# A change to a kernel

A Trainium2 kernel in Tile. Each change is traced through the code before it is run; then its result is given, and at the end why.

## The inputs

From the reference program:

~~~python
D_MODEL = 1024
BATCH = 1
SEQ = 512
DEPTH = 1
MEM_LEN = 256
RET_HEADS = 4
RET_HEAD_DIM = 128
RET_WIDTH = RET_HEADS * RET_HEAD_DIM
DIFF_HEADS = 4
DIFF_HALF_DIM = 64
DIFF_V_DIM = 2 * DIFF_HALF_DIM
DIFF_WIDTH = DIFF_HEADS * DIFF_V_DIM
MIX_WIDTH = RET_WIDTH + DIFF_WIDTH
IN_COLS = 4 * RET_WIDTH + 3 * DIFF_WIDTH
MEM_HEADS = 4
MEM_HEAD_DIM = D_MODEL // MEM_HEADS
D_FF = 2816
CHUNK = 128
Q_BLOCK = 128
EPS = 1e-6
NEG_BIG = -1e30
NEG_INF = -1e30
BIG = 1e30
NSA_HEADS = 16
NSA_GROUPS = 4
NSA_HPG = NSA_HEADS // NSA_GROUPS
NSA_DH = 64
NSA_SCALE = NSA_DH ** -0.5
CMP_BLOCK = 32
CMP_STRIDE = 16
CMP_HIDDEN = 128
SEL_BLOCK = 64
SEL_TOPK = 16
N_LOCAL_FORCED = 2
WINDOW = 512
SEL_QBLOCK = 32
WIN_QBLOCK = 128
ML_HEADS = 4
ML_DH = 128
ML_CHUNK = 64
CONV_WIDTH = 4
MEM_DH = 128
MEM_SCALE = MEM_DH ** -0.5
D_FF_2 = -(-8 * D_MODEL // (3 * 256)) * 256
N_BRANCH = 3
NSA_Q = NSA_HEADS * NSA_DH
NSA_KV = NSA_GROUPS * NSA_DH
ML_W = ML_HEADS * ML_DH
def setup_inputs(seed=0):
    out = dict(first_inputs(seed))
    for name, value in second_inputs(seed + 1).items():
        if name != "x":
            out[name + "_2"] = value
    return out
def setup_inputs(seed=0):
    import zlib
    import numpy as np
    out = dict(_drawn_inputs(seed))
    spreads = {}
    factors = {'norm_ffn1': 3.304,
     'ret_norm': 5.545,
     'diff_q_norm': 4.184,
     'diff_k_norm': 4.155,
     'diff_norm': 3.497,
     'norm_mem_q': 8.0,
     'norm_mem_kv': 8.0,
     'mem_q_norm': 8.0,
     'mem_k_norm': 8.0,
     'norm_ffn2': 6.054,
     'cmp_pe_k_2': 64.0,
     'ml_conv_b_2': 28.545,
     'g_mem_2': 5.377,
     'cmp_w1_k_2': 5.018,
     'cmp_w2_k_2': 5.064,
     'cmp_pe_v_2': 8.0,
     'ml_head_g_2': 8.0}
    for name, (base, spread) in spreads.items():
        noise = np.random.default_rng([zlib.crc32(name.encode()), seed]).standard_normal(out[name].shape)
        drawn = base * np.exp(spread * noise) if base else spread * noise
        out[name] = __import__('jax').numpy.asarray(drawn.astype(out[name].dtype))
    for name, factor in factors.items():
        out[name] = (out[name] * factor).astype(out[name].dtype)
    return out
~~~

## The kernel

This version passes the check below. Parts that the changes do not touch are left out, as marked.

~~~python
import math
from contextlib import ExitStack
import concourse.bass as bass
import concourse.tile as tile
from concourse import mybir
from concourse._compat import with_exitstack
F32 = mybir.dt.float32
F32R = mybir.dt.float32r
BF16 = mybir.dt.bfloat16
AF = mybir.ActivationFunctionType
ALU = mybir.AluOpType
AX = mybir.AxisListType
P = 128
S = 512
NT = S // P
D = 1024
KD = D // P
FF = 2816
NF = FF // P
EPS = 1e-6
GAINS = ["norm_ffn1", "norm_mix", "norm_mem_q", "norm_mem_kv", "norm_ffn2", "norm_out",
         "g_pre_mix_2", "g_mem_2", "g_post_mix_2", "g_pre_ffn_2", "g_post_ffn_2"]
# ... lines 23 to 26 left out
class Ctx:
    def __init__(self, ctx, tc, aps):
        self.tc = tc
        self.nc = tc.nc
        self.a = aps
# ... lines 32 to 39 stand in the diff
        self.hv = None
        self.qv = None
    def nm(self, s):
        self.n += 1
        return f"{s}_{self.n}"
    def q(self, shape, dt=F32):
        return self.qp.tile(shape, dt, tag="q", name=self.nm("q"))
    def b(self, shape=(P, 512), dt=F32):
        return self.bp.tile(list(shape), dt, tag="b", name=self.nm("b"))
    def half(self, dt=F32):
        if self.hv is None or self.hv[1] != dt:
            self.hv = (self.q([P, 2, 512], dt), dt)
            return self.hv[0][:, 0, :]
        t = self.hv[0][:, 1, :]
        self.hv = None
        return t
# ... lines 56 to 69 left out
    def ps(self, shape=(P, 512)):
        return self.psp.tile(list(shape), F32, tag="ps", name=self.nm("ps"))
    def copy_hi(self, out, in_, gain=None):
        if gain is None:
            return self.nc.scalar.copy(out, in_)
        return self.nc.scalar.mul(out, in_, gain)
    def lo(self, out, in_, hi, gain=None):
        if gain is None:
            return self.nc.vector.tensor_sub(out, in_, hi.bitcast(F32))
        return self.nc.vector.scalar_tensor_tensor(out, in_, gain, hi.bitcast(F32), op0=ALU.mult, op1=ALU.subtract)
    def split(self, hi, lo, in_, gain=None, pin=False):
        a = self.copy_hi(hi, in_, gain)
        b = self.lo(lo, in_, hi, gain)
# ... lines 83 to 98 stand in the diff
        self.order = []
        self.raw = {}
        self.hl = {}
# ... lines 102 to 110 stand in the diff
            n = 1
            for v in src.shape[1:]:
                n *= v
# ... lines 114 to 126 stand in the diff
                h = k.q([P, n], F32R)
                l = k.q([P, n], F32R)
                k.split(h, l, t)
                self.hl[self.ns] = (h, l)
            else:
                self.hl[self.ns] = (t, None)
# ... lines 133 to 138 stand in the diff
        for n in range(2):
# ... lines 140 to 146 stand in the diff
                k.nc.sync.dma_start(x[d], xT[d])
            for n in range(2):
                k.nc.sync.dma_start(raw[n][:, c], self.order[n][1][:, c])
            if d == 0:
                k.nc.sync.dma_start(gains, k.a["gains"])
            else:
                k.nc.sync.dma_start(x[d], xT[d])
            k.nc.sync.dma_start(x[d + 1], xT[d + 1])
# ... lines 155 to 162 stand in the diff
        self.n += 1
        return r
class Norm:
    def __init__(self, k, cols=S, scale=None):
        self.k, self.cols, self.scale = k, cols, scale
        self.acc = k.b([P, cols])
        self.first = True
    def add_fast(self, x):
        k = self.k
        t = self.acc if self.first else k.b([P, self.cols])
        k.nc.scalar.activation(t, x, AF.Square)
        if not self.first:
            k.nc.vector.tensor_add(self.acc, self.acc, t)
        self.first = False
    def add(self, x, gain=None):
        k = self.k
        t = self.acc if self.first else k.b([P, self.cols])
        if gain is None:
            k.nc.gpsimd.tensor_tensor(t, x, x, op=ALU.mult)
        else:
            k.nc.scalar.activation(t, x, AF.Square, scale=gain)
        if not self.first:
            k.nc.gpsimd.tensor_tensor(self.acc, self.acc, t, op=ALU.add)
        self.first = False
    def sums(self):
        k = self.k
        nt = self.cols // P
        p = k.ps([P, nt])
        for t in range(nt):
            k.mm(p[:, t : t + 1], self.acc[:, t * P : (t + 1) * P], k.ones[:, 0:1], True, True)
        return p
    def finish(self, out_t=None, out_b=None):
        k = self.k
        nt = self.cols // P
        p = self.sums()
        v = k.small([P, nt], "nv")
        k.nc.vector.tensor_scalar(v, p, 1.0 / D, EPS, op0=ALU.mult, op1=ALU.add)
        r = k.small([P, nt], "nr") if out_t is None else out_t
        k.rsqrt(r, v)
        return lambda: k.bcast(r, nt, out_b)
# ... lines 203 to 205 left out
def _bcast(k, r, nt, out=None):
    dg = k.b([P, nt, P])
    for t in range(nt):
        k.nc.vector.tensor_scalar(dg[:, t, :], k.ident, r[:, t : t + 1], None, op0=ALU.mult)
    p = k.ps([P, nt * P])
    for t in range(nt):
        k.mm(p[:, t * P : (t + 1) * P], k.ones, dg[:, t, :], True, True)
    o = k.b([P, nt * P]) if out is None else out
    k.nc.scalar.copy(o, p)
    return o
Ctx.rsqrt = _rsqrt
Ctx.bcast = _bcast
# ... lines 218 to 268 stand in the diff
                w = k.W.next((key, d, f // 8))
            c = f % 8
            k.mm3(p, w[0][:, c * P : (c + 1) * P], w[1][:, c * P : (c + 1) * P],
                  g[f][:, 0, :], g[f][:, 1, :], f == 0, f == NF - 1)
        yield d, p
def next_x(k, x, xs, d, gain, norm, pin=False):
    t = k.q([P, 2, S], F32R)
# ... lines 276 to 281 stand in the diff
        debt += c * rate
        while debt > 0 and fill is not None:
            f = next(fill, None)
            if f is None:
                fill = None
# ... lines 287 to 292 stand in the diff
        nonlocal first
        if first is not None:
            r = first()
            first = r if callable(r) else None
    def flush():
        while pend:
            pend.pop(0)()
    for si, (kind, key, take) in enumerate(specs):
        if kind == "T":
            w = k.W.next(key)
            n = xs[0].shape[-1]
            p = k.ps([P, n])
            for kk in range(KD):
                k.mm3(p, w[0][:, kk * P : (kk + 1) * P], w[1][:, kk * P : (kk + 1) * P],
                      xs[kk][:, 0, :], xs[kk][:, 1, :], kk == 0, kk == KD - 1)
                if si == 1 and kk in (1, 4):
# ... lines 309 to 313 left out
        else:
            n = xs[0].shape[-1] // P
            ps = [k.ps() for _ in range(n)]
            for s in range(4):
                w = k.W.next(key + (s,))
                for j in range(2):
                    kk = 2 * s + j
# ... lines 321 to 344 left out
class Mixer:
    def __init__(self, k):
        self.k = k
    def order(self, W, a):
# ... lines 349 to 372 left out
    def head_specs(self, rt):
# ... lines 374 to 376 left out
        def norm(lst):
            def take(p, t):
                z = k.b()
                nc.scalar.mul(z, p, rt[:, t : t + 1])
                sq = k.b()
                head_norm(k, z, z, 64, 8, sq)
                lst.append(z)
            return take
        def vals(lst):
            def take(p, t):
                if t % 2 == 0:
                    lst.append(k.q([P, 2, 512]))
                nc.scalar.mul(lst[-1][:, t % 2, :], p, rt[:, t : t + 1])
            return take
        return norm(self.qz), norm(self.kz), vals(self.v), vals(self.rv)
    def q_stack(self):
        k, nc = self.k, self.k.nc
        self.Q = []
        for h in range(4):
# ... lines 396 to 399 left out
            g0, g1 = self.qg[0:64], self.qg[64:128]
# ... lines 401 to 423 left out
    def attention(self, cat):
# ... lines 425 to 487 left out
        steps = [(h, i) for h in range(4) for i in range(NT)]
# ... lines 489 to 511 left out
    def ret_specs(self, rb):
        k, nc = self.k, self.k.nc
        self.rq, self.rk, self.rg = [], [], []
        def tr(lst):
            def take(p):
                t = k.half()
                nc.vector.tensor_mul(t, p, rb)
                lst.append(t)
            return take
        def gate(p):
# ... lines 522 to 588 left out
class Memory:
    M = 256
    def __init__(self, k, src, gain):
        nc = k.nc
        self.k = k
        self.xs, self.norm = [], None
        self.rt = None
        norm = Norm(k, self.M)
        for d in range(0, KD, 2):
            raw = k.b([P, 2, self.M])
# ... lines 599 to 604 left out
        self.norm = norm
    def finish(self, tag):
        k = self.k
        self.rt = k.const([P, 2], "rt_" + tag)
        self.rb = k.b([P, self.M])
        return self.norm.finish(self.rt, self.rb)
class MemAttn:
    def __init__(self, k):
        self.k = k
        self.kz = [[], []]
        self.K, self.V = [], {}
# ... lines 616 to 624 left out
    def kv(self, mem):
        k, nc = self.k, self.k.nc
        def keys(c):
            def take(p, t):
                z = k.b()
                nc.scalar.mul(z, p, mem.rt[:, t : t + 1])
                sq = k.b()
                head_norm(k, z, z, 256, 2, sq)
                self.kz[c].append(z)
            return take
        def vals(c):
            def take(p, t):
                v = k.q([P, 2, 512], F32R)
                k.split(v[:, 0, :], v[:, 1, :], p, mem.rt[:, t : t + 1])
                self.V[t, c] = v
# ... lines 640 to 661 left out
    def queries(self, c, rt):
        k, nc = self.k, self.k.nc
        self.qz = getattr(self, "qz", {})
        def take(p, t):
            z = k.half()
            nc.scalar.mul(z, p, rt[:, t : t + 1])
            sq = k.b()
            head_norm(k, z, z, 256, 2, sq)
            self.qz[c, t] = z
# ... lines 671 to 784 left out
class Mlstm:
    def __init__(self, k, rt, rb):
        self.k, self.rt, self.rb = k, rt, rb
        self.q, self.kk, self.v, self.o = [], [], [], []
        self.hg = k.const([P, 4], "hg")
        k.nc.vector.tensor_scalar(self.hg, k.vec["head_g"], 0.5, None, op0=ALU.mult)
    def conv(self, lst, base):
        k, nc = self.k, self.k.nc
        W = k.vec["conv_w"].rearrange("p (c j) -> p c j", j=4)
        def take(p):
            c = base + len(lst)
            z = k.b()
            nc.vector.tensor_mul(z, p, self.rb)
            y = k.half()
            nc.scalar.activation(y, z, AF.Identity, bias=k.vec["conv_b"][:, c : c + 1], scale=W[:, c, 3:4])
            for j in range(3):
                n = 3 - j
                nc.vector.scalar_tensor_tensor(y[:, n:], z[:, : S - n], W[:, c, j : j + 1], y[:, n:], op0=ALU.mult, op1=ALU.add)
            nc.scalar.activation(z, y, AF.Tanh, scale=0.5)
            nc.vector.scalar_tensor_tensor(y, z, 1.0, y, op0=ALU.add, op1=ALU.mult)
            lst.append(y)
# ... lines 806 to 817 left out
    def gates(self, p):
# ... lines 819 to 828 left out
        G = k.q([P, 2, S])
# ... lines 830 to 875 left out
    def core(self, y):
# ... lines 877 to 883 left out
        def A(h):
# ... lines 885 to 890 left out
            for j in range(NT):
                d = k.half()
                for i in range(j, NT):
                    src = dg[:, j, :] if i == j else pe[:, i * P : (i + 1) * P]
# ... lines 895 to 948 left out
def merge(k, b, xs, ys, rb, yd, prev):
# ... lines 950 to 955 left out
    for d in range(KD):
        w = k.W.next(("gm", b, d))
        p = k.ps()
        for kk in range(KD):
# ... lines 960 to 965 left out
        def gate(p=p, t=t):
# ... lines 967 to 971 left out
        for kk in range(n):
# ... lines 973 to 986 left out
def merge_last(k, ys, gd, prev, cat):
# ... lines 988 to 996 left out
    ps = {}
    def product(d, ks):
        if d not in ps:
            ps[d] = k.ps(), k.W.next(("proj", 0, d))
        p, w = ps[d]
        for kk in ks:
            k.mm3(p, w[0][:, kk * P : (kk + 1) * P], w[1][:, kk * P : (kk + 1) * P],
                  ys[kk][:, 0, :], ys[kk][:, 1, :], kk == 0, kk == n - 1)
# ... lines 1005 to 1020 left out
class Nsa:
# ... lines 1022 to 1028 left out
    def __init__(self, k, rt, rb):
        self.k, self.rt, self.rb = k, rt, rb
        self.V = [None] * NT
        self.Kg, self.Qg = {}, {}
        self.cz = {}
        self.at = (0, 0)
        self.done = 0
# ... lines 1036 to 1038 left out
    def take_v(self, p, t):
        k = self.k
        v = k.q([P, 2, 4, 2, 64], F32R)
        src = p.rearrange("p (b g d) -> p b g d", b=2, g=4)
# ... lines 1043 to 1046 left out
    def take_c(self, which, c):
        def take(p):
            k, nc = self.k, self.k.nc
            if c == 0:
                self.cz[which] = k.q([P, 4, 256])
            z = self.cz[which]
            for j in range(2):
                r = slice(64 * j, 64 * j + 64)
                for par in range(2):
                    nc.vector.tensor_mul(z[64 * par : 64 * par + 64, 2 * c + j, :], p[r, par::2], self.rb[r, par::2])
        return take
    def compress(self):
        k, nc = self.k, self.k.nc
        w1, acc = {}, {}
        for which in "kv":
# ... lines 1062 to 1064 left out
        for which in "kv":
            acc[which] = k.b([P, P])
            self.pe_sum(nc.gpsimd if which == "k" else nc.vector, which, w1[which], acc[which])
        for which in "kv":
# ... lines 1069 to 1074 left out
            pb = k.ps([P, 2])
# ... lines 1076 to 1105 left out
    def second(self, which, hid):
# ... lines 1107 to 1123 left out
    def take_k(self, g):
        def take(p):
            k, nc = self.k, self.k.nc
            z = k.b()
            nc.vector.tensor_mul(z, p, self.rb)
            kh = k.q([P, NT, 2, P], F32R)
            kl = k.q([P, NT, 2, P], F32R)
            for b in range(2):
                r, o = slice(64 * b, 64 * b + 64), slice(64 - 64 * b, 128 - 64 * b)
                v = z[r].rearrange("p (j t) -> p j t", j=NT)
                k.split(kh[r, :, b, :], kl[r, :, b, :], v)
                nc.gpsimd.tensor_copy(kh[o, :, b, :], kh[r, :, b, :].bitcast(F32))
                nc.gpsimd.tensor_copy(kl[o, :, b, :], kl[r, :, b, :].bitcast(F32))
            self.Kg[g] = (kh, kl)
        return take
    def take_q(self, g, c):
        def take(p):
# ... lines 1141 to 1203 left out
        self.gate = gq.rearrange("p t (h c) -> p t h c", c=3)
# ... lines 1205 to 1208 left out
    def attention(self, yd):
# ... lines 1210 to 1219 left out
        gate = self.gate
# ... lines 1221 to 1262 left out
        def out(g, i, o):
            t = k.b()
            nc.scalar.copy(t[0:64], o[64:128])
            y = ydst[g]
            ov = o[0:64].rearrange("p (c h t) -> p c h t", c=2, h=2)
            tv = t[0:64].rearrange("p (c h t) -> p c h t", c=2, h=2)
            for h in range(2):
                nc.vector.tensor_add(y[64 * h : 64 * h + 64, :, i * P : (i + 1) * P], ov[:, :, h, :], tv[:, :, h, :])
        steps = [(g, i) for g in range(4) for i in range(NT)]
        prs, outs = {}, {}
        queue = []
        def pv(n, j, b, t):
            g, i = steps[n]
            first = n not in outs
# ... lines 1277 to 1291 left out
        for n in range(len(steps) + 1):
# ... lines 1293 to 1300 left out
            if n > 0:
                g1, i1 = steps[n - 1]
# ... lines 1303 to 1338 left out
def out_proj(k, key, cat, kord):
    for d0 in range(0, KD, 2):
        ps = [k.ps(), k.ps()]
        ws = [k.W.next((key, d0)), k.W.next((key, d0 + 1))]
        n = len(kord)
        cuts = [(kord[:-1], (0, 1)), (kord[-1:], (0, 1))] if d0 == 0 else [(kord, (0,)), (kord, (1,))]
        for ks, ds in cuts:
            for d in ds:
                for kk in ks:
                    w = ws[d]
                    k.mm3(ps[d], w[0][:, kk * P : (kk + 1) * P], w[1][:, kk * P : (kk + 1) * P],
                          cat[kk][:, 0, :], cat[kk][:, 1, :], kk == kord[0], kk == kord[-1])
                if kord[-1] in ks and d0 > 0:
# ... lines 1352 to 1356 left out
def tile_block(ctx: ExitStack, tc: tile.TileContext, aps, out):
    nc = tc.nc
    k = Ctx(ctx, tc, aps)
    W = k.W = Stream(k)
    dr = ctx.enter_context(tc.tile_pool(name="dr", bufs=1, space=bass.MemoryType.DRAM))
    k.ones = k.const([P, P], "ones")
    nc.vector.memset(k.ones, 1.0)
# ... lines 1364 to 1375 stand in the diff
            if c is None:
                break
            ns -= c
    ffn_order(0, "ffn1_w1", "ffn1_w3", "ffn1_w2")
    Mixer(k).order(W, aps)
    MemAttn(k).order_kv(W, aps)
    for d in range(KD):
        W.add(("w_out", d), aps["w_out"][d])
    MemAttn(k).order_q(W, aps)
    for n in range(4):
        W.add(("k2", n), aps["w_k2"][n])
    for s in range(4):
        W.add(("v2", 0, s), aps["w_v2"][0][:, s * 1024 : (s + 1) * 1024])
    for d in range(KD):
        W.add(("mo", d), aps["mem_w_o"][d])
    ffn_order(1, "ffn2_w1", "ffn2_w3", "ffn2_w2")
    second_order(W, aps)
    gains = k.const([P, len(GAINS), KD], "gains")
    G = {n: gains[:, i, :] for i, n in enumerate(GAINS)}
    x = [k.half() for d in range(KD)]
    first = W.start(x, aps["xT"], gains)
    k.ident = k.const([P, P], "ident")
    nc.sync.dma_start(k.ident, aps["ident"])
    vecs = k.const([P, sum(w for _, w in VECS)], "vecs")
    nc.sync.dma_start(vecs, aps["vecs"])
    k.vec, o = {}, 0
# ... lines 1402 to 1414 stand in the diff
        next_x(k, x, xs, d, G["norm_mix"][:, d : d + 1], norm)
    M = Mixer(k)
    M.consts()
    rt = k.rt = k.const([P, NT], "rt")
    rb = k.rb = k.const([P, S], "rb")
    tq, tk, tv, trv = M.head_specs(rt)
    u = units(k, [("R", (n, 0), t) for n, t in (("dq", tq), ("dk", tk), ("dv", tv), ("rv", trv))], xs,
              lambda: norm.finish(rt, rb))
# ... lines 1423 to 1428 left out
    tq, tk, tg = M.ret_specs(rb)
# ... lines 1430 to 1439 left out
    xs, norm = [], Norm(k)
# ... lines 1441 to 1451 left out
    def take_k2(p):
        t = k.b([P, 256])
        nc.vector.tensor_mul(t, p, mem2.rb)
        nc.sync.dma_start(k2d[n2[0]], t)
        n2[0] += 1
    def take_v2(p, t):
        o = k.b()
        nc.scalar.mul(o, p, mem2.rt[:, t : t + 1])
        nc.sync.dma_start(v2d[t], o)
    fill = units(k, [("T", ("k2", n), take_k2) for n in range(4)] + [("R", ("v2", 0), take_v2)], mem2.xs,
                 lambda: mem2.finish("m2"))
    cat = [None] * KD
    def attn():
        yield from MA.attention([0, 1], cat)
        yield from MA.q_stack(1)
# ... lines 1467 to 1478 stand in the diff
    for d, p in ffn_down(k, "ffn2_w2", g):
        nc.vector.scalar_tensor_tensor(x[d], p, 0.5, x[d], op0=ALU.mult, op1=ALU.add)
        next_x(k, x, xs, d, gc[:, d : d + 1], norm)
        norm5.add(x[d], G["norm_out"][:, d : d + 1])
    run_all(second_mix(k, G, x, xs, norm, norm5, k2d, v2d, dr, out))
def second_order(W, a):
# ... lines 1485 to 1510 left out
            W.add(("nq", 2 * g + c), a["w_nq"][2 * g + c])
    for n in range(*Nsa.GATES[3:]):
        W.add(("gm0", n), a["w_gm"][n])
    for d in range(KD):
# ... lines 1515 to 1523 stand in the diff
    nc, W = k.nc, k.W
    rt, rb = k.rt, k.rb
    x5d = dr.tile([KD, P, S], F32, name="x5d")
    def first():
        pa, pb = norm.sums(), norm5.sums()
        v = k.small([P, NT], "nv")
        r4 = k.small([P, NT], "r4")
        nc.vector.tensor_scalar(v, pa, 1.0 / D, EPS, op0=ALU.mult, op1=ALU.add)
        k.rsqrt(r4, v)
        v5 = k.small([P, NT], "v5")
        nc.vector.tensor_mul(v5, pb, r4)
        nc.vector.tensor_mul(v5, v5, r4)
        nc.vector.tensor_scalar(v5, v5, 1.0 / D, EPS, op0=ALU.mult, op1=ALU.add)
        k.rsqrt(rt, v5)
        nc.vector.tensor_mul(rt, rt, r4)
        def second():
            k.bcast(rt, NT, rb)
            r4b = k.bcast(r4, NT)
            for d in range(KD):
                nc.vector.scalar_tensor_tensor(x[d], x[d], G["norm_out"][:, d : d + 1], r4b, op0=ALU.mult, op1=ALU.mult)
                nc.sync.dma_start(x5d[d], x[d])
# ... lines 1545 to 1553 left out
    ns = Nsa(k, rt, rb)
    yield from units(k, [("T", ("q2", h), take_q2) for h in range(4)] + [("R", ("mlv", 0), ml.take_v)], xs, first)
    x.clear()
    for h in range(0, 4, 2):
        t2 = k.q([P, 2, 2, 256], F32R)
        for j in range(2):
            raw = k.b([P, 256])
# ... lines 1561 to 1563 left out
    for t in range(2):
        raw = k.b()
# ... lines 1566 to 1588 left out
    def take_gate(d):
        def take(p):
            t = k.b()
            nc.vector.tensor_mul(t, p, rb)
            nc.scalar.activation(t, t, AF.Tanh, scale=0.5)
            nc.sync.dma_start(gd[d], t)
# ... lines 1595 to 1606 left out
    def fill2():
        for g in range(4):
            u = units(k, [("T", ("gm0", n), take_gate(n)) for n in range(*ns.GATES[g : g + 2])], xs)
            yield from part(u, ns.TP * 650)
            yield from ns.compressed_t(g)
            yield from u
            if g < 3:
                yield lambda: ns.at >= (g, ns.FROM)
                yield from ns.group(g + 1, xs)
        xs.clear()
        for c in range(3):
            yield lambda: ns.done > c
            load_y(c)
            yield 2000
    yield from weave2(ns.attention(ynd), fill2(), ns.rate)
    load_y(3)
    cat = []
    yield from merge_last(k, ys, gd, Yd[1], cat)
    del ys
    for d in range(KD):
# ... lines 1627 to 1633 stand in the diff
    halves = (slice(0, 256), slice(256, 512))
    yw = [[], []]
    pns = [Norm(k, 256), Norm(k, 256)]
    def product(h, d):
        p = k.ps([P, 256])
        w, c = ws[d], halves[h]
        for kk in range(KD):
            k.mm3(p, w[0][:, kk * P : (kk + 1) * P], w[1][:, kk * P : (kk + 1) * P],
                  cat[kk][:, 0, c], cat[kk][:, 1, c], kk == 0, kk == KD - 1)
        t = k.quarter()
        yw[h].append(t)
        nc.scalar.copy(t, p)
        pns[h].add_fast(t)
    def resid(h):
        last = pns[h].finish()
        return lambda: resid2(h, last())
    def resid2(h, pb):
        c = halves[h]
        norm = Norm(k, 256)
        for d in range(KD):
# ... lines 1654 to 1661 stand in the diff
    product(1, 0)
    last = resid(0)
    product(1, 1)
    last()
    for d in range(2, KD):
        product(1, d)
    del ws
    cat.clear()
    def finish():
        last = [n.finish(None, rbf[:, c]) for n, c in norms]
        def second():
            for f in last:
# ... lines 1674 to 1684 stand in the diff
            p = k.ps()
            for d in range(4):
                k.tr(p[:, d * P : (d + 1) * P], x[4 * c + d][:, t * P : (t + 1) * P])
            nc.scalar.copy(o[:, c, :], p)
        xt.append(o)
    x.clear()
    ffn_out(k, "down", g, xt, gb, out)
def ffn_out(k, key, g, xt, gb, out):
    nc = k.nc
    last = 6
    ps = [[k.ps(), k.ps()] for t in range(NT)]
    def chunk(t, f, w, cs=(0, 1)):
# ... lines 1697 to 1706 stand in the diff
            for j, w in enumerate(ws):
                chunk(t, NF - last + j, w, cs)
        ss = k.small([P, 2], "os")
        ys = []
        for c in range(2):
# ... lines 1712 to 1714 left out
            ys.append(y)
# ... lines 1716 to 1719 left out
        for c, y in enumerate(ys):
            nc.vector.scalar_tensor_tensor(y, y, r, xt[t][:, c, :], op0=ALU.mult, op1=ALU.add)
            (nc.sync, nc.scalar)[c].dma_start(out[t][:, c * 512 : (c + 1) * 512], y)
def weave2(main, fill, rate):
    debt, gate = 0.0, None
    def step():
# ... lines 1726 to 1728 left out
        gate = None
# ... lines 1730 to 1732 left out
        elif callable(f):
            gate = f
# ... lines 1735 to 1751 left out
    while True:
        f = step()
        if f is None:
            break
        yield f
    assert fill is None
def _stat(w):
    import numpy as np
    K, N = w.shape
    return np.ascontiguousarray(w.reshape(K // P, P, N // P, P).transpose(2, 1, 0, 3)).reshape(N // P, P, K)
def _mov(w):
    import numpy as np
    K, N = w.shape
    return np.ascontiguousarray(w.reshape(K // P, P, N // 512, 512).transpose(2, 1, 0, 3)).reshape(N // 512, P, K * 4)
def _host(inputs):
    import numpy as np
    i = {n: np.asarray(v) for n, v in inputs.items()}
    o = {}
# ... lines 1770 to 1777 stand in the diff
    o["w_out"] = _stat(i["w_out"][0])
    o["w_mk"], o["w_mv"] = _mov(i["mem_w_kv"][0][:, :D]), _mov(i["mem_w_kv"][0][:, D:])
    o["w_mq"], o["mem_w_o"] = _mov(i["mem_w_q"][0]), _stat(i["mem_w_o"][0])
# ... lines 1781 to 1787 stand in the diff
    c = lambda j, a, b: w[:, off[j] + a : off[j] + b]
    o["w_q2"] = _stat(c(6, 0, 512))
    o["w_mlv"] = _mov(c(3, 1024, 1536))
    o["w_nv"] = _mov(np.concatenate([c(1, 768, 1024), c(1, 1280, 1536)], axis=1))
    o["w_mlqk"] = _stat(c(3, 0, 1024))
    z = lambda n: np.zeros((D, n), np.float32)
    o["w_gt"] = _stat(np.concatenate([c(4, 0, 4), z(28), c(4, 4, 8), z(28), c(2, 0, 48), z(16)], axis=1))
    o["w_mlo"] = _stat(c(5, 0, 512))
    o["w_nck"], o["w_ncv"] = _stat(c(1, 0, 256)), _stat(c(1, 256, 512))
    o["w_nk"] = _stat(np.concatenate([c(1, b + 64 * g, b + 64 * g + 64) for g in range(4) for b in (512, 1024)], axis=1))
    o["w_nq"] = _stat(c(0, 0, 1024))
    o["w_gm"] = _stat(c(7, 0, 3072))
    for n in ("w_proj_nsa", "w_proj_ml", "w_proj_mem", "w_out", "w_ffn_in"):
        o[n if n != "w_out" else "w_out_2"] = _stat(i[n + "_2"][0])
    o["w_ffn_down"] = i["w_ffn_down_2"][0].reshape(NF, P, D)
    o["g_post_rows"] = np.broadcast_to(i["g_post_ffn_2"][0].reshape(1, 2, S), (P, 2, S))
# ... lines 1804 to 1830 left out
def kernel(**inputs):
# ... lines 1832 to 1836 left out
    arrays, aps = {}, {}
    for name, a in host.items():
        arrays[f"in_{name}_dram"] = a
        aps[name] = nc.dram_tensor(f"in_{name}_dram", a.shape, mybir.dt.from_np(a.dtype), kind="ExternalInput").ap()
# ... lines 1841 to 1846 left out
~~~

## The check

Each version is built for the chip and then run in the instruction-level simulator with its race detector on. The run must end, and the outputs must be finite and agree with the reference within bounds. A version can fail by a data race, a semaphore race, a deadlock, NaN or inf, wrong values, a read of memory that it has not written, or a refusal by the build. The simulator fills memory that was never written with NaN and refuses most reads of bytes that still belong to an earlier tile. Tile gives a tile its slot at its first write; tiles of one tag take their slots in the order in which the code first writes them, while other ready work may be reordered; a deadlock over slots is found when the kernel is built.

## Change 1, to the kernel above

~~~diff
--- before.py
+++ after.py
@@ -32,8 +32,8 @@
         pool = lambda name, bufs, **kw: ctx.enter_context(tc.tile_pool(name=name, bufs=bufs, **kw))
         self.cp = pool("cp", 1)
         self.rawp = pool("raw", Stream.RAW)
-        self.qp = pool("q", 41)
-        self.bp = pool("b", 8)
+        self.qp = pool("q", 38)
+        self.bp = pool("b", 10)
         self.sp = pool("sm", 4)
         self.psp = pool("ps", 8, space=bass.MemoryType.PSUM)
         self.n = 0
@@ -83,16 +83,20 @@
         if pin:
             self.tc.keep_in_program_order(a)
             self.tc.keep_in_program_order(b)
-    def mm(self, out, a, b, start, stop):
-        return self.nc.tensor.matmul(out, a, b, start=start, stop=stop)
+    def mm(self, out, a, b, start, stop, skip=False):
+        return self.nc.tensor.matmul(out, a, b, start=start, stop=stop, skip_group_check=skip)
     def tr(self, out, in_, n=P):
         return self.nc.tensor.transpose(out, in_, self.ident[:n, :n])
     def mm3(self, out, ah, al, bh, bl, start, stop):
         self.mm(out, ah, bh, start, False)
         self.mm(out, ah, bl, False, False)
         self.mm(out, al, bh, False, stop)
+    def mm3s(self, out, ah, al, bh, bl, start, stop):
+        self.mm(out, ah, bh, start, False, True)
+        self.mm(out, ah, bl, False, False, True)
+        self.mm(out, al, bh, False, stop, True)
 class Stream:
-    RAW = 4
+    RAW = 6
     AHEAD = 4
     def __init__(self, k):
         self.k = k
@@ -102,9 +106,13 @@
         self.nd = 0
         self.ns = 0
         self.n = 0
+        self.nsum = 0
+        self.pairs = {}
     def add(self, key, src, split=True):
         self.order.append((key, src, split))
     def _dma(self):
+        while self.nd < len(self.order) and self.order[self.nd][1] is None:
+            self.nd += 1
         if self.nd < len(self.order):
             key, src, _ = self.order[self.nd]
             k = self.k
@@ -114,13 +122,22 @@
             t = k.rawp.tile([P, n], F32, tag="raw", name=k.nm("raw"))
             k.nc.sync.dma_start(t, src)
             self.raw[self.nd] = t
+            split = self.order[self.nd][2]
+            if isinstance(split, tuple) and split[2] == 0:
+                split[0][split[1]] = [t]
             self.nd += 1
     def _split(self):
         if self.ns < len(self.order):
             k = self.k
+            key, src, split = self.order[self.ns]
+            if isinstance(split, tuple) and split[2] != 0:
+                self.hl[self.ns] = self._pair_split(self.ns)
+                self.ns += 1
+                if split[2] == "a22":
+                    self._dma()
+                return
             if self.ns >= self.nd:
                 self._dma()
-            key, src, split = self.order[self.ns]
             t = self.raw.pop(self.ns)
             if split:
                 n = t.shape[1]
@@ -133,6 +150,39 @@
             self.ns += 1
             if split:
                 self._dma()
+    def _sums(self, n):
+        k, nc = self.k, self.k.nc
+        _, _, split = self.order[n]
+        if not isinstance(split, tuple) or split[2] not in ("s12", "s34"):
+            return
+        d, key, what = split
+        if what == "s12":
+            while n >= self.nd:
+                self._dma()
+            d[key].append(self.raw.pop(n))
+        f1, f2 = (t.rearrange("p (k c) -> p k c", c=P) for t in d[key][:2])
+        t = k.q([P, 2, 4, P])
+        eng = nc.gpsimd
+        if what == "s12":
+            eng.tensor_tensor(t[:, 0], f2[:, 0::2], f2[:, 1::2], op=ALU.add)
+            eng.tensor_tensor(t[:, 1], t[:, 0], f1[:, 0::2], op=ALU.subtract)
+        else:
+            eng.tensor_tensor(t[:, 0], f1[:, 0::2], f2[:, 0::2], op=ALU.subtract)
+            eng.tensor_tensor(t[:, 1], f1[:, 1::2], d[key][2][:, 1], op=ALU.subtract)
+        d[key].append(t)
+    def _pair_split(self, n):
+        k = self.k
+        d, key, what = self.order[n][2]
+        if what == "a22":
+            f2 = d[key][1].rearrange("p (k c) -> p k c", c=P)
+            t = k.q([P, 2, 4, P], F32R)
+            k.split(t[:, 0], t[:, 1], f2[:, 1::2])
+            del d[key]
+            return t[:, 0], t[:, 1]
+        t = d[key][2 if what == "s12" else 3].rearrange("p a k c -> p (a k c)")
+        h, l = k.q([P, 1024], F32R), k.q([P, 1024], F32R)
+        k.split(h, l, t)
+        return h, l
     def start(self, x, xT, gains):
         k = self.k
         raw, hl = [], []
@@ -140,7 +190,9 @@
             raw.append(k.rawp.tile([P, 1024], F32, tag="raw", name=k.nm("raw")))
             hl.append((k.q([P, 1024], F32R), k.q([P, 1024], F32R)))
             self.hl[n] = hl[n]
-        self.nd = self.ns = 2
+            d, key, _ = self.order[n][2]
+            d[key] = [raw[n]]
+        self.nd = self.ns = self.nsum = 2
         for d in range(0, KD, 2):
             c = slice(d * P, (d + 2) * P)
             if d == 0:
@@ -155,8 +207,12 @@
         self._dma()
         return [lambda c=slice(d * P, (d + 2) * P): [k.split(hl[n][0][:, c], hl[n][1][:, c], raw[n][:, c], pin=True) for n in range(2)]
                 for d in range(0, KD, 2)]
+    SUMS = 2
     def next(self, key):
         while self.ns <= min(self.n + self.AHEAD, len(self.order) - 1):
+            while self.nsum <= min(self.ns + self.SUMS, len(self.order) - 1):
+                self._sums(self.nsum)
+                self.nsum += 1
             self._split()
         assert self.order[self.n][0] == key, (key, self.order[self.n][0])
         r = self.hl.pop(self.n)
@@ -218,51 +274,193 @@
 def run_all(gen):
     for _ in gen:
         pass
-def ffn_up(k, keys, xs, finish, halves=None):
-    nc = k.nc
-    g = []
-    rb = None
-    def evac(pa, pb):
-        h = k.b()
-        nc.vector.tensor_mul(h, pa, rb)
-        nc.scalar.activation(h, h, AF.Silu)
-        u = k.b()
-        nc.vector.tensor_mul(u, pb, rb)
-        nc.vector.tensor_mul(u, u, h)
-        t = k.q([P, 2, S], F32R)
-        k.split(t[:, 0, :], t[:, 1, :], u)
-        g.append(t)
-    def pair(f):
-        return [(k.ps(), k.W.next((key, f))) for key in keys]
-    def product(ps, c=slice(0, S)):
-        for kk in range(KD):
-            for p, w in ps:
-                k.mm3(p[:, c], w[0][:, kk * P : (kk + 1) * P], w[1][:, kk * P : (kk + 1) * P],
-                      xs[kk][:, 0, c], xs[kk][:, 1, c], kk == 0, kk == KD - 1)
-    ps = pair(0)
-    if halves is None:
-        product(ps)
+class Operands:
+    H = 256
+    def __init__(self, k):
+        self.k = k
+        self.b1, self.b2, self.th, self.tl = [], [], [], []
+    def gained(self, x, g):
+        o = self.k.b()
+        self.k.nc.scalar.mul(o, x, g)
+        return o
+    def first(self, x1, x2, g1, g2):
+        k, c = self.k, slice(0, self.H)
+        b1, b2 = k.half(F32R).rearrange("p (s t) -> p s t", s=2), k.q([P, 2, S], F32R)
+        k.split(b1[:, 0], b1[:, 1], x1[:, c], g1)
+        k.split(b2[:, 0, c], b2[:, 1, c], x2[:, c], g2)
+        self.b1.append(b1)
+        self.b2.append(b2)
+    def second(self, j, x1, x2, g1, g2):
+        k = self.k
+        z1, z2 = self.gained(x1, g1), self.gained(x2, g2)
+        c = slice(self.H, S)
+        k.split(self.b2[j][:, 0, c], self.b2[j][:, 1, c], z2[:, c])
+        self.sums(z1, z2)
+    def both(self, x1, x2, g1, g2):
+        k = self.k
+        z1, z2 = self.gained(x1, g1), self.gained(x2, g2)
+        b1, b2 = k.half(F32R).rearrange("p (s t) -> p s t", s=2), k.q([P, 2, S], F32R)
+        k.split(b1[:, 0], b1[:, 1], z1[:, : self.H])
+        k.split(b2[:, 0], b2[:, 1], z2)
+        self.b1.append(b1)
+        self.b2.append(b2)
+        self.sums(z1, z2)
+    def sums(self, z1, z2):
+        k, nc, H = self.k, self.k.nc, self.H
+        t = k.q([P, 4, H])
+        nc.vector.tensor_sub(t[:, 1], z2[:, H:], z1[:, H:])
+        nc.vector.tensor_add(t[:, 0], z1[:, :H], t[:, 1])
+        nc.vector.tensor_sub(t[:, 2:4], z2.rearrange("p (c t) -> p c t", c=2), t[:, 0:1].to_broadcast([P, 2, H]))
+        h, l = k.q([P, 4, H], F32R), k.q([P, 4, H], F32R)
+        k.split(h, l, t)
+        self.th.append(h)
+        self.tl.append(l)
+    def of(self, name, j):
+        if name == "b11":
+            return self.b1[j][:, 0], self.b1[j][:, 1]
+        if name in ("b21", "b22"):
+            c = slice(0, self.H) if name == "b21" else slice(self.H, S)
+            return self.b2[j][:, 0, c], self.b2[j][:, 1, c]
+        i = ("t2", "t3", "t4", "t1").index(name)
+        return self.th[j][:, i], self.tl[j][:, i]
+def up_steps(n, early):
+    if early:
+        o = [(0, 1), (0, 2), (1, 1), (1, 2), (0, 6), (0, 5), (0, 7), (1, 6), (0, 4), (0, 3), (1, 5), (1, 7)]
     else:
-        ps += pair(1)
-        for n, m in enumerate(ps):
-            if n in (1, 2):
-                halves = halves()
-            product([m], slice(0, 256))
-        product(ps, slice(256, 512))
-    for f in range(len(ps) // 2, NF):
-        more = pair(f)
-        for n, m in enumerate(more):
-            product([m])
-            if n == 0 and rb is None:
-                last = finish()
-        if rb is None:
-            rb = last()
-        ps += more
-        while len(ps) > 0:
-            evac(ps.pop(0)[0], ps.pop(0)[0])
-    return g
+        o = [(0, 1), (0, 2), (0, 6), (0, 5), (0, 7)]
+    for i in range(2 if early else 1, n):
+        o += [(i, 1), (i - 1, 4), (i - 1, 3), (i, 2), (i, 6), (i, 5), (i, 7)]
+    return o + [(n - 1, 4), (n - 1, 3)]
+class UpPairs:
+    LEFT = {1: ("f1", 0), 2: ("f1", 1), 3: ("s34", 1), 4: ("a22", 0), 5: ("s12", 0), 6: ("s12", 1), 7: ("s34", 0)}
+    RIGHT = {1: "b11", 2: "b21", 3: "b22", 4: "t4", 5: "t1", 6: "t2", 7: "t3"}
+    def __init__(self, k, keys, ops, finish, halves=None):
+        self.k, self.keys, self.ops = k, keys, ops
+        self.finish, self.halves = finish, halves
+        self.w, self.bank, self.c = {}, {}, {}
+        self.rb = None
+        self.g = [k.half() if n is None else None for n in range(NF)]
+    def weights(self, n, what):
+        if (n, what) not in self.w:
+            self.w[n, what] = [self.k.W.next((key, n, what)) for key in self.keys]
+        return self.w[n, what]
+    def product(self, n, num, bank, first, ks=None):
+        k = self.k
+        what, at = self.LEFT[num]
+        ws = self.weights(n, what)
+        for m in range(2):
+            h, l = ws[m]
+            for j in range(KD // 2) if ks is None else ks:
+                if what == "f1":
+                    c = slice((2 * j + at) * P, (2 * j + at + 1) * P)
+                    wh, wl = h[:, c], l[:, c]
+                elif what == "a22":
+                    wh, wl = h[:, j], l[:, j]
+                else:
+                    c = slice((4 * at + j) * P, (4 * at + j + 1) * P)
+                    wh, wl = h[:, c], l[:, c]
+                bh, bl = self.ops.of(self.RIGHT[num], j)
+                k.mm3s(bank[:, m], wh, wl, bh, bl, first and m == 0 and j == 0, j == KD // 2 - 1)
+    def copy(self, bank):
+        z = self.k.b([P, 2, 256])
+        self.k.nc.scalar.copy(z, bank)
+        return z
+    def out(self, f, half, z, src):
+        k, nc = self.k, self.k.nc
+        c = slice(256 * half, 256 * half + 256)
+        nc.vector.tensor_mul(z, src, self.rb[:, c].unsqueeze(1).to_broadcast([P, 2, 256]))
+        nc.scalar.activation(z[:, 0], z[:, 0], AF.Silu)
+        if self.g[f] is None:
+            self.g[f] = k.half()
+        nc.gpsimd.tensor_tensor(self.g[f][:, c], z[:, 0], z[:, 1], op=ALU.mult)
+    def take(self, n, num):
+        k, nc = self.k, self.k.nc
+        b, c = self.bank, self.c
+        if num in (1, 6, 7):
+            c[n, num] = self.copy(b[n, "x"])
+        if num == 2:
+            z = c.pop((n, 1))
+            nc.vector.tensor_add(z, z, b[n, "z"])
+            c[n, 11] = z
+            del b[n, "z"]
+        if num == 7:
+            z = c.pop((n, 7))
+            nc.vector.tensor_add(z, z, b[n, "y"])
+            self.out(2 * n + 1, 1, z, z)
+        if num == 4:
+            self.out(2 * n + 1, 0, k.b([P, 2, 256]), b.pop((n, "x")))
+        if num == 3:
+            z = c.pop((n, 6))
+            nc.vector.tensor_add(z, z, b.pop((n, "y")))
+            self.out(2 * n, 1, z, z)
+    def run(self):
+        k = self.k
+        steps = up_steps(NF // 2, self.halves is not None)
+        last = None
+        held = []
+        halves = self.halves
+        skip = 0
+        for i, (n, num) in enumerate(steps):
+            if skip:
+                skip -= 1
+                continue
+            which = {1: "x", 6: "x", 7: "x", 4: "x", 5: "y", 3: "y", 2: "z"}[num]
+            first = num in (1, 5, 2)
+            if first:
+                self.bank[n, which] = k.ps([P, 2, 256])
+            if i == 0:
+                self.bank[n, "z"] = k.ps([P, 2, 256])
+                for j in range(KD // 2):
+                    self.product(n, 1, self.bank[n, "x"], True, [j])
+                    self.product(n, 2, self.bank[n, "z"], True, [j])
+                    if halves is not None and j == 1:
+                        halves = halves()
+                self.take(n, 1)
+                self.take(n, 2)
+                skip = 1
+            else:
+                self.product(n, num, self.bank[n, which], first)
+                if (n, num) == (1, 1) and halves is not None:
+                    halves = halves()
+                self.take(n, num)
+            if (n, num) == (0, 6):
+                last = self.finish()
+            if (n, num) == (0, 5):
+                self.rb = last()
+            if self.rb is not None:
+                for m in [m for m in (0, 1) if (m, 11) in self.c] if n <= 1 else [n]:
+                    if (m, 11) in self.c:
+                        z = self.c.pop((m, 11))
+                        self.out(2 * m, 0, z, z)
+            if num == 4:
+                self.w.pop((n, "a22"))
+            if num == 3:
+                self.w.pop((n, "s34"))
+            if num == 5:
+                self.w.pop((n, "s12"))
+            if num == 2 or i == 0:
+                self.w.pop((n, "f1"))
+        return self.g
+def split_g(k, g, f):
+    t = k.q([P, 2, S], F32R)
+    k.split(t[:, 0, :], t[:, 1, :], g[f])
+    g[f] = t
 def ffn_down(k, key, g):
-    for d in range(KD):
+    ps = [k.ps() for _ in range(4)]
+    for f in range(NF):
+        if f == 0:
+            split_g(k, g, 0)
+        if f + 1 < NF:
+            split_g(k, g, f + 1)
+        if f % 2 == 0:
+            w = k.W.next((key, "a", f // 2))
+        for d in range(4):
+            c = slice((f % 2) * 512 + d * P, (f % 2) * 512 + (d + 1) * P)
+            k.mm3(ps[d], w[0][:, c], w[1][:, c], g[f][:, 0, :], g[f][:, 1, :], f == 0, f == NF - 1)
+    for d in range(4):
+        yield d, ps[d]
+    del ps
+    for d in range(4, KD):
         p = k.ps()
         for f in range(NF):
             if f % 8 == 0:
@@ -276,6 +474,10 @@
     k.split(t[:, 0, :], t[:, 1, :], x[d], gain, pin)
     xs.append(t)
     norm.add(x[d])
+def next_pair(x, ops, d, gain, norm):
+    ops.both(x[d], x[d + 1], gain[:, d : d + 1], gain[:, d + 1 : d + 2])
+    norm.add(x[d])
+    norm.add(x[d + 1])
 def weave(main, fill, rate):
     debt = 0.0
     for c in main:
@@ -287,6 +489,18 @@
                 break
             debt -= f
     return fill
+def up_order(W, keys, srcs, early):
+    seen = set()
+    for n in range(NF // 2):
+        W.pairs[n, keys] = {}
+    for n, num in up_steps(NF // 2, early):
+        what = UpPairs.LEFT[num][0]
+        if (n, what) in seen:
+            continue
+        seen.add((n, what))
+        for key, src in zip(keys, srcs):
+            raw = {"f1": lambda: src[2 * n], "s12": lambda: src[2 * n + 1]}.get(what, lambda: None)()
+            W.order.append(((key, n, what), raw, (W.pairs[n, keys], key, 0 if what == "f1" else what)))
 def units(k, specs, xs, first=None):
     pend = []
     def begin():
@@ -1364,12 +1578,12 @@
     k.mhalf = k.const([P, 16], "mhalf")
     nc.gpsimd.memset(k.mhalf, -0.5)
     def ffn_order(n, gate, up, down):
-        for f in range(NF):
-            W.add((gate, f), aps[gate][f])
-            W.add((up, f), aps[up][f])
-        for d in range(KD):
+        up_order(W, (gate, up), (aps[gate], aps[up]), False)
+        for f in range(NF // 2):
+            W.add((down, "a", f), aps[down + "a"][f])
+        for d in range(4, KD):
             for c in range(3):
-                W.add((down, d, c), aps[down][d][:, c * 1024 : min(FF, (c + 1) * 1024)])
+                W.add((down, d, c), aps[down][d - 4][:, c * 1024 : min(FF, (c + 1) * 1024)])
     def go(gen, ns):
         while ns > 0:
             c = next(gen, None)
@@ -1402,13 +1616,16 @@
     for n, w in VECS:
         k.vec[n] = vecs[:, o : o + w]
         o += w
-    xs, norm = [], Norm(k)
+    ops, norm = Operands(k), Norm(k)
+    for d in range(0, KD, 2):
+        first[d // 2]()
+        next_pair(x, ops, d, G["norm_ffn1"], norm)
+    x.clear()
+    g = UpPairs(k, ("ffn1_w1", "ffn1_w3"), ops, norm.finish).run()
+    del ops
     for d in range(KD):
-        if d % 2 == 0:
-            first[d // 2]()
-        next_x(k, x, xs, d, G["norm_ffn1"][:, d : d + 1], norm, True)
-    g = ffn_up(k, ("ffn1_w1", "ffn1_w3"), xs, norm.finish)
-    del xs
+        x.append(k.half())
+        nc.scalar.dma_start(x[d], aps["xT"][d])
     xs, norm = [], Norm(k)
     for d, p in ffn_down(k, "ffn1_w2", g):
         nc.vector.scalar_tensor_tensor(x[d], p, 0.5, x[d], op0=ALU.mult, op1=ALU.add)
@@ -1467,12 +1684,19 @@
         yield from MA.attention([2, 3], cat)
     run_all(weave(attn(), fill, RATES["mem"]) or ())
     del mem2
-    xs, norm = [], Norm(k)
+    ops, norm = Operands(k), Norm(k)
+    x3d = dr.tile([KD, P, S], F32, name="x3d")
     for d, p in out_proj(k, "mo", cat, list(range(KD))):
         nc.vector.tensor_add(x[d], p, x[d])
-        next_x(k, x, xs, d, G["norm_ffn2"][:, d : d + 1], norm)
-    g = ffn_up(k, ("ffn2_w1", "ffn2_w3"), xs, norm.finish)
-    del xs
+        if d % 2 == 1:
+            next_pair(x, ops, d - 1, G["norm_ffn2"], norm)
+        nc.scalar.dma_start(x3d[d], x[d])
+    x.clear()
+    g = UpPairs(k, ("ffn2_w1", "ffn2_w3"), ops, norm.finish).run()
+    del ops
+    for d in range(KD):
+        x.append(k.half())
+        nc.scalar.dma_start(x[d], x3d[d])
     gc = k.const([P, KD], "gc")
     nc.vector.tensor_mul(gc, G["norm_out"], G["g_pre_mix_2"])
     xs, norm, norm5 = [], Norm(k), Norm(k)
@@ -1515,9 +1739,7 @@
         W.add(("proj", 0, d), a["w_proj_nsa"][d])
     for d in range(KD):
         W.add(("wo2", d), a["w_out_2"][d])
-    for f in range(NF):
-        W.add(("gate", f), a["w_ffn_in"][f])
-        W.add(("up", f), a["w_ffn_in"][NF + f])
+    up_order(W, ("gate", "up"), (a["w_ffn_in"][0:NF], a["w_ffn_in"][NF : 2 * NF]), True)
     for f in range(NF):
         W.add(("down", f), a["w_ffn_down"][f])
 def second_mix(k, G, x, xs, norm, norm5, k2d, v2d, dr, out):
@@ -1627,7 +1849,8 @@
         t = k.half()
         nc.sync.dma_start(t, x5d[d])
         x.append(t)
-    xs = [k.q([P, 2, S], F32R) for d in range(KD)]
+    ops = Operands(k)
+    x6d = dr.tile([KD, P, S], F32, name="x6d")
     rbf = k.rb
     norms = []
     ws = [k.W.next(("wo2", d)) for d in range(KD)]
@@ -1654,8 +1877,14 @@
             y = yw[h][d]
             nc.vector.scalar_tensor_tensor(y, y, G["g_post_mix_2"][:, d : d + 1], pb, op0=ALU.mult, op1=ALU.mult)
             nc.vector.tensor_add(x[d][:, c], x[d][:, c], y)
-            k.split(xs[d][:, 0, c], xs[d][:, 1, c], x[d][:, c], G["g_pre_ffn_2"][:, d : d + 1])
+            if d % 2 == 1:
+                g = G["g_pre_ffn_2"]
+                a = (x[d - 1], x[d], g[:, d - 1 : d], g[:, d : d + 1])
+                ops.first(*a) if h == 0 else ops.second(d // 2, *a)
             norm.add(x[d][:, c])
+            nc.scalar.dma_start(x6d[d][:, c], x[d][:, c])
+        if h == 1:
+            x.clear()
         norms.append((norm, c))
     for d in range(KD):
         product(0, d)
@@ -1674,11 +1903,14 @@
                 f()
             return rbf
         return second
-    g = ffn_up(k, ("gate", "up"), xs, finish, lambda: resid(1))
-    xs.clear()
+    g = UpPairs(k, ("gate", "up"), ops, finish, lambda: resid(1)).run()
+    del ops
     gb = k.q([P, 2, S])
     nc.sync.dma_start(gb, k.a["g_post_rows"])
     xt = []
+    for d in range(KD):
+        x.append(k.half())
+        nc.scalar.dma_start(x[d], x6d[d])
     for t in range(NT):
         o = k.q([P, 2, S])
         for c in range(2):
@@ -1697,10 +1929,14 @@
         for c in cs:
             k.mm3(ps[t][c], g[f][:, 0, t * P : (t + 1) * P], g[f][:, 1, t * P : (t + 1) * P],
                   w[0][:, c * 512 : (c + 1) * 512], w[1][:, c * 512 : (c + 1) * 512], f == 0, f == NF - 1)
+    split_g(k, g, 0)
     for f in range(NF - last):
+        split_g(k, g, f + 1)
         w = k.W.next((key, f))
         for t in range(NT):
             chunk(t, f, w)
+    for f in range(NF - last + 1, NF):
+        split_g(k, g, f)
     ws = [k.W.next((key, f)) for f in range(NF - last, NF)]
     for t in range(NT):
         for cs in ((0, 1),) if t < NT - 1 else ((0,), (1,)):
@@ -1770,8 +2006,11 @@
     o["xT"] = np.ascontiguousarray(i["x"][0].T).reshape(KD, P, S)
     o["gains"] = np.stack([i[n][0].reshape(KD, P).T for n in GAINS], axis=1)
     o["ident"] = np.eye(P, dtype=np.float32)
-    for n in ("ffn1_w1", "ffn1_w3", "ffn1_w2"):
+    for n in ("ffn1_w1", "ffn1_w3"):
         o[n] = _stat(i[n][0])
+    for n in ("ffn1_w2", "ffn2_w2"):
+        o[n + "a"] = np.ascontiguousarray(i[n][0][:, :512].reshape(NF // 2, 2, P, 512).transpose(0, 2, 1, 3)).reshape(NF // 2, P, 1024)
+        o[n] = _stat(i[n][0][:, 512:])
     w = i["w_in"][0]
     for j, n in enumerate(("rq", "rk", "rv", "rg", "dq", "dk", "dv")):
         o["w_" + n] = (_stat if n in ("rq", "rk", "rg") else _mov)(w[:, j * 512 : (j + 1) * 512])
@@ -1781,7 +2020,7 @@
     o["w_k2"], o["w_v2"] = _stat(i["w_mem_kv_2"][0][:, :512]), _mov(i["w_mem_kv_2"][0][:, 512:])
     memT = lambda m: m[0].T.reshape(KD // 2, 2, P, 256).transpose(0, 2, 1, 3)
     o["memT"], o["mem2T"] = memT(i["mem"]), memT(i["mem_2"])
-    for n in ("ffn2_w1", "ffn2_w3", "ffn2_w2"):
+    for n in ("ffn2_w1", "ffn2_w3"):
         o[n] = _stat(i[n][0])
     w = i["w_in_2"][0]
     off = np.cumsum([0, 1024, 1536, 48, 1536, 8, 512, 512, 3072])
~~~

### Trace

1. The diff, in its order.
- Pools: `q` 41 → 38 slots, `b` 8 → 10, `raw` 4 → 6.
- `mm`/`mm3s`: `skip_group_check` on one form of matmul.
- `Stream`: entries whose source is None, `_sums` (one new `q` tile per call), `_pair_split`, `SUMS = 2`; `start` seeds `d[key]`.
- `Operands`, `up_steps`, `UpPairs` replace `ffn_up` by seven products per pair of row blocks. PSUM tiles are `[P, 2, 256]`, banks x, y, z.
- `split_g`, a new `ffn_down`, `next_pair`, `up_order`, and host layouts `ffn*_w2a`.
- x is reloaded from `xT`, `x3d` or `x6d` after each up-projection.
- `second_mix`: `xs` becomes `ops`; `resid2` calls `ops.first`/`second`.
- `ffn_out`: `split_g` before use.

2. Space. q tile 2·512·4 = 4 KiB, b tile 2 KiB, raw tile 4 KiB. Before: 164 + 16 + 16 = 196 KiB. After: 152 + 20 + 24 = 196 KiB. The total does not grow.

3. Is the algebra right? Left: f1 even = A11, f1 odd = A12, f2 even = A21, f2 odd = A22. `s12` gives S1 = A21+A22 and S2 = S1−A11. `s34` gives S3 = A11−A21 and S4 = A12−S2.
Right: t[1] = B22−B12 = T3; t[0] = B11+T3 = T2; t[2] = B21−T2 = −T4; t[3] = B22−T2 = T1. `("t2", "t3", "t4", "t1")` matches those indices.
Bank x collects P1, P6, P7, then A22·(B21−T2), which is C21. Copy 6 plus y (P5+P3) is C12, copy 7 plus y (P5) is C22, and P1+z is C11. The `out` targets agree, so values come out right.

4. Accumulation flags. `first and m == 0 and j == 0` starts once per 2 KiB bank. The Trainium skill's PSUM page says that such a matmul clears the whole bank's bits over the quadrants written, so m = 1 overwrites at j = 0 and adds later. Adding product 6 after ScalarE's copy of x is a synchronised read in mid-group, which that page allows. At i = 0, x and z are separate banks. No fault here.

5. Key order. Without `early`: f1_0, s12_0, s34_0, f1_1, a22_0, s12_1, and so on, gate then up. `weights` asks at the first use of each `(n, what)`, over the same `up_steps`. The assertion in `next` holds. Pops follow last uses: f1 after 2, s12 after 5, s34 after 3, a22 after 4.

6. Raw slots. A pair holds two f1 and two f2 tiles; f1 of the next pair makes six. The seventh, the next f2, needs f1_n released by the `s34` sums, which stand earlier in the entry order. The early order wants s12_1 after s34_0, again with f1_0 free. Six slots serve.

7. q slots in the first FFN. Operands: b1 2, b2 4, th 4, tl 4 = 14. g is 22 halves, 11 tiles. At g[20]: 14 + 10 + s12_10 4 + s34_10 4 = 32, plus the new one. In `ffn_down` at d = 6: 22 split g + 4 x + 6 xs + 6 for the weights of d = 7 = 38. The next prefetch waits for a chunk of d = 7, whose matmuls need no later q tile. It is tight but moves on.

8. q slots in `second_mix`, before the third FFN. Who is live when the first `quarter` is written?
- x: eight `k.half()` loaded from `x5d`: 4 tiles.
- cat: eight entries read as `cat[kk][:, 0, c]` and `[:, 1, c]` up to column 512, a full q tile each: 8.
- `ws = [k.W.next(("wo2", d)) for d in range(KD)]`: 8 entries of h and l: 16.
- Prefetch: `self.ns <= min(self.n + self.AHEAD, ...)` at wo2[7] splits four more entries, which are f1_0 gate, f1_0 up, f1_1 gate, f1_1 up in the early order: 8.
- `while self.nsum <= min(self.ns + self.SUMS, ...)` with ns at wo2[7]+4 reaches +6, which is s12_0 gate and up. Each runs `t = k.q([P, 2, 4, P])`: 2.
Sum: 4 + 8 + 16 + 8 + 2 = 38, the whole pool. The old code had 36 of 41 here, leaving five.

9. Can one of the 38 be released before the next q tile? x is needed in `resid2`. The f1 splits are read by `UpPairs`, which needs `ops`, whose tiles come later. The s12 sums are read by the s12 split, whose h and l are allocated at the first `weights` call, also later. cat and wo2[d] are read last by `product(1, d)`.

10. Can `product(1, 0)` run without the quarter? `product(0, 0)` to `product(0, 7)` each take `p = k.ps([P, 256])`: eight tiles, all eight PSUM slots. Each is released only by `nc.scalar.copy(t, p)`, where t is `k.quarter()`. `product(1, 0)` takes the ninth PSUM tile and so needs the first copy. That copy needs a q slot, and the slot needs some `product(1, ...)`. This is a cycle.

11. Is the quarter a q tile? The body of `quarter` is left out. The printed `__init__` sets `self.qv` beside `self.hv` and lists only cp, raw, q, b, sm and ps. Sixteen quarters of 1 KiB are made in all, and up to ten must be alive together. In b these ten would fill at least five of the eight tiles that the earlier pool had, with two `Norm` accumulators in b as well, so b is not likely their home. q is the fitting one. Could a spare half left from before help? x would then start in it and span five tiles, which makes the count 39.

12. Remaining places. `x3d` and `x6d` are DRAM tiles written whole before they are read. The GpSimd operands in `_sums` and `out` are SBUF tiles, so the ban on PSUM for that engine holds. In `out`, VectorE has one PSUM source. `split_g` comes before each use in `ffn_out`: f+1 through 16, then 17 to 21.

13. Weighing. Algebra, flags, key order and raw slots hold. The one fault found is the q pool, full at 38 before the first quarter, with release only through matmuls that wait on banks held by the quarter's copy. Allocation follows code order, so reordering does not avoid it, and the build would be expected to report the cycle. The doubt is in the unseen `quarter` and `merge_last`. The forecast is a slot deadlock.

Verdict before the run: it deadlocks (chance of passing: 17 in 100).

### Result

The version deadlocked.

~~~text
DeadlockException: Deadlock detected!
Tile raw_3127_17459 (needed by I-17460, InstDMACopy from kernel.py::123) is waiting for a slot of tag 'raw' of pool 'raw' (bufs=6); all of that tag's slots are held by raw_3107_17417, raw_3110_17423, raw_3113_17429, raw_3116_17435, raw_3119_17441, raw_3123_17450.
Tile q_3143_17661 (needed by I-17662, InstTensorCopy from kernel.py::1868) is waiting for a slot of tag 'q' of pool 'q' (bufs=38); all of that tag's slots are held by q_2895_16526, q_3054_17140, q_3057_17155, q_3064_17195, q_3071_17235, q_3078_17275, q_3082_17283, q_3083_17284, q_3085_17315, q_3089_17323, q_3090_17324, q_3092_17355, q_3094_17359, q_3095_17360, q_3097_17391, q_3098_17395, q_3099_17398, q_3100_17401, q_3101_17404, q_3102_17407, q_3103_17408, q_3105_17413, q_3106_17414, q_3108_17419, q_3109_17420, q_3111_17425, q_3112_17426, q_3114_17431, q_3115_17432, q_3117_17437, q_3118_17438, [cut]
If the tiles on a line above must be live at the same time, raise bufs= for their tag or give some of them another tag.
  line 2081, in kernel: with tile.TileContext(nc) as tc:
~~~

## Trying a fix

Steps 8 to 11 found this: q_3143_17661, written by I-17662, likely the quarter copy, finds all 38 `q` slots held; the list is cut. raw_3127_17459 is likely its follower, waiting for later `s34` sums. `SUMS = 2` put two sums tiles there; the repair must delay them.

~~~diff
--- before.py
+++ after.py
@@ -208,5 +208,5 @@
         return [lambda c=slice(d * P, (d + 2) * P): [k.split(hl[n][0][:, c], hl[n][1][:, c], raw[n][:, c], pin=True) for n in range(2)]
                 for d in range(0, KD, 2)]
-    SUMS = 2
+    SUMS = 0
     def next(self, key):
         while self.ns <= min(self.n + self.AHEAD, len(self.order) - 1):
~~~

With `SUMS = 0` each sum is made just before its own split, so the two `s12` tiles come after the quarters. Even with x over five tiles, 37 slots are taken before any new quarter tile, and wo2[0] returns two after `product(1, 0)`. Entry order still puts the `s34` sums before the next `s12` split, so raw slots return. No pool grows. The risk is a later shortage in `resid2` that this stop hid, judged small. Chance of passing: 81 in 100.

The patched version passed the check.

The run confirms that holding back the two sums is enough here; the patched version was not run on a chip. It cures the fault. It gives up the lead of two entries that nearly every sum had over its split, in all three up-projections. The try's "the repair must delay them" is too strong: a shorter weight prefetch would also free slots. The blocked copy is the quarter's: counting from the diff's hunk headers, line 1868 is `nc.scalar.copy(t, p)` in `product`, so a quarter does take a `q` tile. That spare halves shape the count is a guess at left-out lines. No run tested the 37.

## Why change 1 failed

The rule comes from the stated check: a tile takes its slot at its first write, in code order within its tag. A prefetched tile whose reader also needs a later tile of the same tag therefore holds its slot while that tile waits. The f1 splits are such tiles: their products need `ops`, first written in `resid2`, after the quarters of `product(0, 0)` to `product(0, 7)`.

Before the change there were 41 slots and no sums tiles, and four full-size entries past `wo2` still left room for the quarters. `SUMS = 0` makes each sum just before its own split, which for `s12` falls in `UpPairs`, after the quarters.

On a chip. The build stops while the instructions are being ordered, so no program exists and nothing reaches a chip.

The trace in hindsight. The forecast was right. Steps 8 and 9 decided it: the prefetch fills `q`, and its tiles cannot be released in time. The stop that step 13's "full at 38 before the first quarter" implies is not the one met. Fifteen names lie between `raw_3127` and `q_3143`. They fit two `Norm` accumulators, seven PSUM tiles, five tiles of squares and one `q` tile, and the instruction numbers fit too, so the blocked copy is that of `product(0, 6)` and earlier quarters had found room. `q_2895`, far older than its neighbours, fits step 11's spare half, though the message does not say so. Step 10's cycle at the ninth PSUM tile is therefore not the one met: the earlier copies release their banks, and `product(1, 0)` can run. The next slots would come from `product(1, 1)`, whose PSUM tile is first written after that of the sums in `resid(0)`; those sums need the squares of `product(0, 6)` and `product(0, 7)`, and so the blocked copy. The trace did not foresee the raw wait. It named no second fault, and the patched version showed none.

To carry over. When a change shrinks a pool and lets a prefetch stream take more tiles per entry, count the prefetched tiles live at each phase boundary, and ask whether their first reader needs tiles of the same tag that are written later.
